# A change to a kernel

A Trainium2 kernel in raw Bass. Each change is traced through the code before it is run; then its result is given, and at the end why.

## The inputs

From the reference program:

~~~python
D_MODEL = 1024
BATCH = 1
SEQ = 512
DEPTH = 2
N_MIXERS = 2
N_A_LAYERS = (DEPTH + 1) // 2
N_B_LAYERS = DEPTH // 2
EPS = 1e-6
HG_HEADS = 6
HG_KDIM = 128
HG_VDIM = 128
HG_CHUNK = 64
HG_F = HG_HEADS * HG_KDIM
HG_V = HG_HEADS * HG_VDIM
MLA_HEADS = 6
MLA_Q_LORA = 384
MLA_KV_LORA = 256
MLA_NOPE = 128
MLA_ROPE = 64
MLA_QK = MLA_NOPE + MLA_ROPE
MLA_VDIM = 128
ROPE_THETA = 10000.0
Q_BLOCK = 128
MEM_LEN = 256
MEM_HEADS = 4
MEM_HDIM = 64
MEM_W = MEM_HEADS * MEM_HDIM
MIX_W = 768
OUT_W = MIX_W + MEM_W
HG_IN_W = 2 * HG_F + 2 * HG_V + MEM_W
MLA_IN_W = MLA_Q_LORA + MLA_KV_LORA + MLA_ROPE + MEM_W
D_FF = 2816
CONV_W = 3
DEPTH_2 = 1
CTX_LEN = 256
GRID_W = 64
W_CONV = 512
W_FNO = 512
N_FGROUPS = 4
N_HEADS = 8
HEAD_DIM = 64
W_ATTN = N_HEADS * HEAD_DIM
WIN_H = 8
WIN_W = 16
Q_BLOCK_W = 16
K_BLOCK_W = 2 * WIN_W
N_BRANCH = 3
NEG_INF = -1e30
D_IN = 4 * W_CONV + 2 * W_FNO + 4 * W_ATTN + N_BRANCH * D_MODEL
KV_LO = 4 * W_CONV + 2 * W_FNO + W_ATTN
def setup_inputs(seed=0):
    out = dict(first_inputs(seed))
    for name, value in second_inputs(seed + 1).items():
        if name != "x":
            out[name + "_2"] = value
    return out
def setup_inputs(seed=0):
    import zlib
    import numpy as np
    out = dict(_drawn_inputs(seed))
    spreads = {}
    factors = {'mix_norm_g': 3.416,
     'ffn_norm_g': 2.847,
     'mem_norm_g': 8.0,
     'mem_q_norm_g': 8.0,
     'mem_k_norm_g': 8.0,
     'conv_b': 2.941,
     'hg_lb_logits': 2.729,
     'hg_out_norm_g': 4.768,
     'mla_qa_norm_g': 8.0,
     'mla_kva_norm_g': 8.0,
     'mla_q_norm_g': 8.0,
     'mla_k_norm_g': 8.0,
     'ctx_2': 8.0,
     'c_ctx_2': 3.944,
     'norm_g_2': 5.454,
     'b_ada_2': 8.0,
     'b_in_2': 8.0,
     'b_conv_2': 64.0,
     'rpb_2': 200.0,
     'w_br_c_2': 2.769}
    for name, (base, spread) in spreads.items():
        noise = np.random.default_rng([zlib.crc32(name.encode()), seed]).standard_normal(out[name].shape)
        drawn = base * np.exp(spread * noise) if base else spread * noise
        out[name] = __import__('jax').numpy.asarray(drawn.astype(out[name].dtype))
    for name, factor in factors.items():
        out[name] = (out[name] * factor).astype(out[name].dtype)
    return out
~~~

## The kernel

This version passes the check below. Parts that the changes do not touch are left out, as marked.

~~~python
from contextlib import ExitStack
import numpy as np
import concourse.bass as bass
from concourse import mybir
from concourse.alu_op_type import AluOpType as ALU
F32, F32R, U32, I32 = mybir.dt.float32, mybir.dt.float32r, mybir.dt.uint32, mybir.dt.int32
ACT = mybir.ActivationFunctionType
AX = mybir.AxisListType.X
P, T, D, KC = 128, 512, 1024, 8
NMEM = 256
FF = 2816
FC = FF // P
# ... lines 13 to 37 left out
S_BF = S_GF + 4
S_O2 = S_BF + 2
# ... lines 40 to 65 left out
        self.eng, self.sem, self.n = eng, sem, 0
# ... lines 67 to 70 left out
def build(nc, dr, out):
    KB = 1024
    base = 16512
    RAW, WHI, WLO, HR, XT, CONST, SCR, WORK = (base + KB * k for k in (0, 16, 32, 48, 80, 96, 106, 118))
    def at(name, off, shape, dt=F32):
# ... lines 76 to 79 left out
    hh = at("hh", HR, [P, KC, T], F32R)
    hl = at("hl", HR + 16 * KB, [P, KC, T], F32R)
    xT = at("xT", XT, [P, KC, T])
# ... lines 83 to 91 left out
    sqacc, rstd = scr[:, 0, :], scr[:, 1, :]
    tb = [scr[:, 2, :], scr[:, 3, :]]
# ... lines 94 to 138 left out
    hh2, hl2 = w("hh2", 0, [P, KC, T], F32R), w("hl2", 16, [P, KC, T], F32R)
# ... lines 140 to 150 left out
    vtmp = w("vtmp", 76, [P, 2, D])
    ctok = hr("ctok", 0, [P, 2, D])
# ... lines 153 to 167 left out
    yT = hr("yT", 0, [P, KC, T])
    ytok = hr("ytok", 16, [P, 4, D])
    ps = nc.alloc_psum_tensor("ps", [P, 8, T], F32)
    def cc(name, a=0, n=None):
        return con[:, COFF[name] + a:COFF[name] + a + (n or dict(CON)[name])]
    def vv(name, j=0, n=1):
        return vec[:, VOFF[name] + j:VOFF[name] + j + n]
# ... lines 175 to 177 left out
    mod = small[:, 64:112]
    gsc = small[:, 112:128]
    chunk_decay = small[:, 128:152]
    rtok = rcol = small[:, 152:156]
# ... lines 182 to 184 left out
    with ExitStack() as ctx:
        def sem(name):
            return ctx.enter_context(nc.semaphore(name))
        raw_ready = [sem("raw_ready0"), sem("raw_ready1")]
        hi_ready, lo_ready = sem("hi_ready"), sem("lo_ready")
        used = sem("used")
        emptied = sem("emptied")
# ... lines 192 to 194 left out
        sq_ready, sq_added, sum_ready, rstd_ready = sem("sq_ready"), sem("sq_added"), sem("sum_ready"), sem("rstd_ready")
# ... lines 196 to 198 left out
        yn_ready, hn_sq, hn_mm, hn_rstd, hn_done = (sem(n) for n in ("yn_ready", "hn_sq", "hn_mm", "hn_rstd", "hn_done"))
# ... lines 200 to 218 left out
        m_mm, m_ev, m_sq, m_rs, m_r2, m_gain, m_rp = (sem(n) for n in ("m_mm", "m_ev", "m_sq", "m_rs", "m_r2", "m_gain", "m_rp"))
        g_sc, g_mx, g_ex, g_pn, g_tp, g_pt, g_pv = (sem(n) for n in ("g_sc", "g_mx", "g_ex", "g_pn", "g_tp", "g_pt", "g_pv"))
        q_act = sem("q_act")
        ctx_in, b_in, dft_in = sem("ctx_in"), sem("b_in"), sem("dft_in")
        vt_c, vt_tr, vt_ev = sem("vt_c"), sem("vt_tr"), sem("vt_ev")
        df_mm, df_ev, df_w = sem("df_mm"), sem("df_ev"), sem("df_w")
        warm_zero = sem("warm_zero")
        first_raw = [sem(f"first_raw{q}") for q in range(3)]
# ... lines 227 to 232 stand in the diff
        Q_MEM = 0
        Q_Y1 = Q_MEM + 16
        Q_CTX = Q_Y1 + 8
        Q_H2 = Q_CTX + 8
        Q_BC = Q_H2 + 8
        Q_BA = Q_BC + 4
        Q_BF = Q_BA + 4
        Q_M2 = Q_BF + 4
# ... lines 241 to 252 left out
        def sqbuf(i):
            return sqacc if i % 2 == 0 else sqx[:]
# ... lines 255 to 261 left out
        FLAT = sum(JOBS, ())
        def place(pr, k):
            return FLAT.index((pr, k))
        def taken(pr, k):
            return sum(j not in (5, 6, 8) for _, j in FLAT[:place(pr, k) + 1])
        def finished(pr, k):
            return sum(j not in (2, 6) for _, j in FLAT[:place(pr, k) + 1])
        def chunks(n):
# ... lines 270 to 275 stand in the diff
        def _(sp):
            def load_x(q):
                sp.dma_start(xtok[:, :, 256 * q:256 * q + 256],
                             dr["x"].rearrange("a (t p) d -> p (a t) d", p=P)[:, :, 256 * q:256 * q + 256]).then_inc(x_in[q], 16)
            def load(s, src):
                if s >= 2:
                    sp.wait_ge(lo_ready, s - 1)
                wd = src.shape[1]
# ... lines 284 to 315 left out
            for tt in range(4):
                sp.wait_ge((y_scd, y_sca)[tt % 2], tt // 2 + 1)
                sp.dma_start(out[0, tt * P:(tt + 1) * P, :], ytok[:, tt, :]).then_inc(out_done, 16)
            sp.wait_ge(out_done, 64)
        @block.tensor
        def _(pe):
            mm = nc.tensor.matmul
            def three(o, wsl, asl, K, moving_w=False):
                for k in range(K):
                    for n, (a, b) in enumerate(((0, 0), (0, 1), (1, 0))):
                        l, r = (wsl(a, k), asl(b, k)) if not moving_w else (asl(b, k), wsl(a, k))
                        last = mm(o, l, r, start=(k == 0 and n == 0), stop=(k == K - 1 and n == 2))
                return last
            def wv(par, cols, width=256, off=0, n=P):
                return lambda a, k: (whi, wlo)[a][:, par, k * cols + off:k * cols + off + n]
            acts = [hh, hl]
            def hv_(k0=0):
                return lambda a, k: acts[a][:, k0 + k, :]
            def first_slot(S, q, ready=split_done, act=None, order=range(8)):
                x = act or hv_()
                pe.wait_ge(lo_ready, S + 1)
                for j, k in enumerate(order):
                    pe.wait_ge(ready, q + j + 1)
                    for b in range(2):
                        o, w_ = ps[:, 2 * (S % 2) + b, :], wv(S % 2, 256, off=b * P)
                        mm(o, w_(0, k), x(0, k), start=(j == 0), stop=False)
                        mm(o, w_(0, k), x(1, k), start=False, stop=False)
                        last = mm(o, w_(1, k), x(0, k), start=False, stop=(j == 7))
# ... lines 344 to 403 left out
                    last = nc.tensor.transpose(ps[:, 4 + n % 2, tt * P:(tt + 1) * P], xtok[:, tt, n * P:(n + 1) * P], cc("ident"))
# ... lines 405 to 415 left out
            for k in range(8):
# ... lines 417 to 419 left out
                for b in range(2):
                    o, w_ = ps[:, b, :], wv(0, 256, off=b * P)
# ... lines 422 to 427 left out
            def norm_sum(n, b=7):
                if 0 < n < 4:
# ... lines 430 to 433 left out
                    mm(ps[:, b, :], onesr[:], sql[:], start=False, stop=True).then_inc(sum_ready, 1)
                    return
                pe.wait_ge(sq_added, 8 * n + 7)
                mm(ps[:, b, :], cc("ones"), sqacc, start=True, stop=False)
                pe.wait_ge(sq_ready, 8 * n + 8)
                mm(ps[:, b, :], cc("ones"), tb[1], start=False, stop=True).then_inc(sum_ready, 1)
            def out_slots(S, q, early=False, act=None, order=range(8)):
# ... lines 441 to 449 left out
                for b in range(2):
                    three(ps[:, 2 * (s % 2) + b, :], wv(s % 2, 256, off=b * P),
                          x, 8).then_inc((half_used, used)[b], 1)
            def out_part(s, j0, j1, order, ready, q, act):
                for j in range(j0, j1):
                    k = order[j]
                    pe.wait_ge(ready, q + j + 1)
                    for b in range(2):
                        o, w_ = ps[:, 2 * (s % 2) + b, :], wv(s % 2, 256, off=b * P)
# ... lines 459 to 462 left out
            def out_rest(S, order, ready, q, act):
# ... lines 464 to 473 left out
                for b in range(2):
                    three(ps[:, 2 * (s % 2) + b, :], wv(s % 2, 256, off=b * P), act, 8).then_inc((half_used, used)[b], 1)
# ... lines 476 to 483 left out
            for k in range(8):
                if k % 2 == 0:
                    pe.wait_ge(*((first_lo, k // 2 + 4) if k < 6 else (lo_ready, 2)))
                for b in range(2):
                    o, w_ = ps[:, 2 + b, :], wv(1, 256, off=b * P)
# ... lines 489 to 497 left out
            for n in range(4):
                pe.wait_ge(ev, 8 + n - 1)
                if n == 1:
                    pe.wait_ge(rstd_ready, 1)
                for j in range(4):
                    k, mt = 2 * n + j // 2, j % 2
                    last = nc.tensor.transpose(ps[:, 5 - n % 2, j * P:(j + 1) * P], mtok[:, mt, k * P:(k + 1) * P], cc("ident"))
# ... lines 505 to 507 left out
            mm(ps[:, 4, 0:NMEM], cc("ones"), msq[:, 2, :], start=True, stop=True).then_inc(sum_ready, 1)
# ... lines 509 to 520 left out
                    last = nc.tensor.transpose(ps[:, b, c:c + P], arow[:, j // 2, j % 2 * P:j % 2 * P + P], cc("ident"))
# ... lines 522 to 544 left out
                nc.tensor.transpose(ps[:, 6, tt:tt + 1], rstdn[0:1, tt * P:(tt + 1) * P], cc("ident")[0:1, 0:1])
# ... lines 546 to 604 left out
                    last = nc.tensor.transpose(ps[:, n % 2, c * P:(c + 1) * P], hk[:, n, c * P:(c + 1) * P], cc("ident"))
# ... lines 606 to 627 left out
            def head_sum(h):
# ... lines 629 to 633 left out
                mm(ps[:, 4 + h % 2, :], cc("ones"), sqbuf(h), start=True, stop=True).then_inc(ho_sum, 1)
# ... lines 635 to 648 left out
                        last = nc.tensor.transpose(ps[:, 6, (2 * e + c) * P:(2 * e + c + 1) * P], prm0[n % 2][:, e, c * P:(c + 1) * P], cc("ident"))
# ... lines 650 to 739 left out
            def job(pr, k):
# ... lines 741 to 765 left out
                elif k < 7:
                    for a_ in range(2):
                        tt = 2 * (k - 5) + a_
# ... lines 769 to 786 left out
                        last = nc.tensor.transpose(ps[:, bank, x * P:(x + 1) * P], rstd4[:, x * P:(x + 1) * P], cc("ident"))
# ... lines 788 to 838 left out
                last = nc.tensor.transpose(ps[:, 7, tt:tt + 1], rstd2[0:1, tt * P:(tt + 1) * P], cc("ident")[0:1, 0:1])
# ... lines 840 to 853 left out
                            last = nc.tensor.transpose(ps[:, 4 + e, c * P:(c + 1) * P], prm[(n - 1) % 2][:, e, c * P:(c + 1) * P], cc("ident"))
# ... lines 855 to 876 left out
                        last = nc.tensor.transpose(ps[:, n, j * P:(j + 1) * P], ctok[:, mt, k * P:(k + 1) * P], cc("ident"))
                    last.then_inc(tr, 1)
            def ctx_sum():
                pe.wait_ge(msq_added, 16)
                mm(ps[:, 6, 0:NMEM], cc("ones"), csq[:, 2, :], start=True, stop=True).then_inc(sum_ready, 1)
            ffn(S_U1, S_D1, 1, ctx_transposes, ctx_sum)
            def kv_ctx(s, b, k0=0, k1=8):
                o, w_ = ps[:, 4 + (s + 1) % 2, b * NMEM:(b + 1) * NMEM], wv(s % 2, 256, off=b * P)
# ... lines 885 to 896 left out
                    last = nc.tensor.transpose(ps[:, 6 + n % 2, i * P:(i + 1) * P], src, cc("ident"))
# ... lines 898 to 913 left out
            for u in range(2):
# ... lines 915 to 926 left out
                three(ps[:, 2 * (s % 2) + 1, :], wv(s % 2, 256, off=P), hv_(), 8).then_inc(used, 1)
# ... lines 928 to 953 left out
            for n in range(17):
# ... lines 955 to 958 left out
                if n:
                    for e in range(2):
# ... lines 961 to 964 left out
                        for c in range(4):
                            last = nc.tensor.transpose(ps[:, 6 + e, c * P:(c + 1) * P], pr2[:, e, c * P:(c + 1) * P], cc("ident"))
                        last.then_inc(w_tp, 1)
                if n < 16:
# ... lines 969 to 973 left out
                    wt = wv(s % 2, 256, off=m % 2 * P)
                    for k in range(4 * (n % 2), 4 * (n % 2) + 4):
                        mm(fill_bank(m), wt(0, k), hh2[:, k, :], start=(k == 0), stop=False)
                        mm(fill_bank(m), wt(0, k), hl2[:, k, :], start=False, stop=False)
                        last = mm(fill_bank(m), wt(1, k), hh2[:, k, :], start=False, stop=(k == 7))
# ... lines 979 to 989 left out
            def branch(S, q, xh, xl):
                pe.wait_ge(split_done, q + 4)
                for s in (S, S + 1):
                    pe.wait_ge(emptied, S - 1)
                    pe.wait_ge(lo_ready, s + 1)
                    for b in (2, 3, 0, 1):
                        if b == 0:
                            pe.wait_ge(emptied, S)
                        last = three(ps[:, 4 * (s - S) + b, :], wv(s % 2, 512, off=b * P),
# ... lines 999 to 1009 left out
            for n in range(8):
# ... lines 1011 to 1013 left out
                for i in range(2):
                    tt = 2 * q + i
                    last = mm(ps[:, 4 + n % 2, i * 256:(i + 1) * 256], fu[:, g, tt * P:(tt + 1) * P], dcc[:], start=True, stop=True)
# ... lines 1017 to 1029 left out
            def y_transposes(k):
                pe.wait_ge(yn_ready, k + 1)
                if 2 <= k < 6:
                    pe.wait_ge(y_ev, k - 1)
                bk = (4 if k < 6 else 0) + k % 2
                for tt in range(4):
                    last = nc.tensor.transpose(ps[:, bk, tt * P:(tt + 1) * P], yT[:, k, tt * P:(tt + 1) * P], cc("ident"))
                last.then_inc(y_tr, 1)
            pe.wait_ge(emptied, S_O2 - 1)
            first_slot(S_O2, Q_M2, order=Y2_ORDER)
            for s in (S_O2 + 1, S_O2 + 2):
                pe.wait_ge(emptied, s - 1)
                pe.wait_ge(lo_ready, s + 1)
                plain(s % 2).then_inc(used, 1)
                y_transposes(2 * (s - S_O2) - 2)
                y_transposes(2 * (s - S_O2) - 1)
# ... lines 1046 to 1064 stand in the diff
            def lo(s, i=None, wd=SLOT):
                n = s + 1 if i is None else 2 * i + (s + 1)
                pool.wait_ge(hi_ready, n)
                nc.gpsimd.tensor_tensor(wlo[:, s % 2, 0:wd], wraw[:, s % 2, 0:wd], whi[:, s % 2, 0:wd].bitcast(F32),
                                        ALU.subtract).then_inc(lo_ready, 1)
            def lo_many(s0, n, wd=SLOT):
                if n % 2:
                    lo(s0, wd=wd)
# ... lines 1073 to 1129 left out
            def bias(p):
                cb, hp = p // 4, p % 4
                off = (0, -8, -8, -16)[cb] + 16
                for e in range(2):
# ... lines 1134 to 1136 left out
                    nc.gpsimd.tensor_tensor(wbm[:, u % 4, :].rearrange("p (r c) -> p r c", c=32), wbias[:, :, 2 * hp + e, off:off + 32],
# ... lines 1138 to 1150 left out
        def _(act):
# ... lines 1152 to 1160 left out
            def conv(s, i=None, step=2):
# ... lines 1162 to 1169 left out
                A(whi[:, s % 2, 0:wd], wraw[:, s % 2, 0:wd], ACT.Copy).then_inc(hi_ready, 1)
            def conv_upto(n):
                while state["conv"] <= min(n, NS - 1):
                    conv(state["conv"])
                    state["conv"] += 1
            def hi(dst, src=None, wd=T):
                q = state["q"]
                act.wait_ge(t_ready, q + 1)
                A(dst, (src if src is not None else tb[q % 2])[:, 0:wd], ACT.Copy).then_inc(thi_ready, 1)
                state["q"] += 1
            def hi_x(g, k):
                A(hh[:, k, :], xT[:, k, :], ACT.Copy, scale=vv(g, k)).then_inc(nx_hi, 1)
            def squares(n, wait, ks=range(8)):
                for k in ks:
                    wait(k)
                    i = 8 * n + k
                    if i >= 2:
                        act.wait_ge(sq_added, i - 1)
                    A(tb[k % 2], xT[:, k, :], ACT.Square).then_inc(sq_ready, 1)
            def sum_hi(n):
                act.wait_ge(sq_added, 8 * n + 8)
                A(sqh[:], sqacc, ACT.Copy).then_inc(ns_hi, 1)
            def rnorm(i, src, dst, scale, eps):
                act.wait_ge(sum_ready, i + 1)
                link(A(dst, src, ACT.Ln, bias=eps, scale=scale))
                A(dst, dst, ACT.Exp, scale=-0.5).then_inc(rstd_ready, 1)
# ... lines 1196 to 1201 left out
            def first_piece(q):
                act.wait_ge(first_raw[q] if q < 3 else raw_ready[0], 16)
                A(whi[:, 0, 512 * q:512 * q + 512], wraw[:, 0, 512 * q:512 * q + 512], ACT.Copy).then_inc(
# ... lines 1205 to 1217 left out
            for q in range(4):
                A(whi[:, 1, 512 * q:512 * q + 512], wraw[:, 1, 512 * q:512 * q + 512], ACT.Copy).then_inc(
# ... lines 1220 to 1228 left out
            A(cspad[:, :, 0:2], vv("cc", 0, 16).rearrange("p (k c) -> p k c", c=2), ACT.Silu).then_inc(ada_cs, 1)
# ... lines 1230 to 1234 left out
            for n in range(8):
# ... lines 1236 to 1238 left out
                A(msq[:, n % 2, :], memT[:, n, :], ACT.Square).then_inc(msq_ready, 1)
# ... lines 1240 to 1252 left out
            def hn_sq_(r, tiles):
                for j, (wait, x) in enumerate(tiles):
# ... lines 1255 to 1259 left out
                    A(sqbuf(i), x, ACT.Square).then_inc(hn_sq, 1)
# ... lines 1261 to 1284 left out
            def keys_by_token(n):
                act.wait_ge(st_tr, n + 1)
                A(hkT[:, n, 0:3, :], ps[:, n % 2, 0:3 * P].rearrange("p (c k) -> p c k", k=P), ACT.Copy).then_inc(st_ta, 1)
# ... lines 1288 to 1292 left out
            def head_square(h):
# ... lines 1294 to 1296 left out
                A(sqbuf(h), ps[:, 2 + h % 2, :], ACT.Square).then_inc(ho_sq, 1)
            def head_hi(h):
                act.wait_ge(y_t, h + 1)
                A(oh0[:, h, :], ps[:, 4 + h % 2, :], ACT.Copy).then_inc(y_hi, 1)
            def mem_hi(hp):
                act.wait_ge(e_pv, 4 * hp + 4)
                A(oh0[:, 6 + hp, :], ps[:, 7, :], ACT.Copy).then_inc(y_hi, 1)
# ... lines 1304 to 1335 left out
            def out_proj(S, n, g=None):
                conv_upto(S + 1)
                conv_upto(S + 2)
                for j in range(4):
                    conv_upto(S + j + 1)
                    for k in (2 * j, 2 * j + 1):
                        i = 8 * n + k
                        if k == 6:
                            act.wait_ge(half_taken, n // 2 + 1)
# ... lines 1345 to 1348 left out
                        act.wait_ge(sq_added, i - 1)
                        A(tb[k % 2], xT[:, k, :], ACT.Square).then_inc(sq_ready, 1)
# ... lines 1351 to 1355 left out
            def ffn_up(S, layer):
# ... lines 1357 to 1360 left out
                with act.Fori(0, 11) as i:
                    for u in range(2):
# ... lines 1363 to 1375 left out
                        A(gh[:].rearrange("p c t -> p (c t)")[:, bass.ds((2 * i + u) * T, T)], scr[:, 2 * u, :],
                          ACT.Copy).then_inc(f_hi, 1)
                state["conv"] = S + 24
            def ffn_down(S, n, g=None, between=None):
                for k in range(8):
# ... lines 1381 to 1388 left out
                    act.wait_ge(sq_added, i - 1)
                    A(tb[k % 2], xT[:, k, :], ACT.Square).then_inc(sq_ready, 1)
# ... lines 1391 to 1402 left out
            def lat_hi(c):
                A(lh[:, c - 2, :], z1[:, c, :], ACT.Copy, scale=vv("qa", c - 2) if c < 5 else vv("kva", c - 5)).then_inc(nl_hi, 1)
            def hn_square(i, x):
                act.wait_ge(hn_mm, i - 1)
                A(sqbuf(i), x, ACT.Square).then_inc(hn_sq, 1)
# ... lines 1408 to 1433 left out
            A(sqk[0:64, :], z1[0:64, 7, :], ACT.Square).then_inc(krs, 1)
# ... lines 1435 to 1437 left out
            def squares_and_weights(pr, k):
                if k < 5:
# ... lines 1440 to 1443 left out
                    A(sqt[:, k, :], x, ACT.Square).then_inc(m_sq, 1)
# ... lines 1445 to 1448 left out
            def job(pr, k):
                if k in (5, 6):
# ... lines 1451 to 1455 left out
                    for a in range(2):
                        tt = 2 * (k - 5) + a
# ... lines 1458 to 1469 left out
            for n in range(22):
# ... lines 1471 to 1489 left out
                if 1 <= n < 21:
                    nch = chunks(n - 1)
                    for e in range(2):
# ... lines 1493 to 1495 left out
                        A(ptm[:, e, 0:nch, :], ps[:, 4 + e, 0:nch * P].rearrange("p (c t) -> p c t", t=P), ACT.Copy).then_inc(g_pt, 1)
# ... lines 1497 to 1517 left out
            def ctx_squares(n0):
                for n in range(n0, n0 + 2):
# ... lines 1520 to 1522 left out
                    A(csq[:, n % 2, :], ctxT[:, n, :], ACT.Square).then_inc(msq_ready, 1)
# ... lines 1524 to 1542 left out
            def values_by_column(j):
# ... lines 1544 to 1546 left out
                for cb in range(4):
                    src = wvr[:, j, :].rearrange("p (r c) -> p r c", c=64)[:, :, KCS[cb]:KCS[cb] + 32]
                    last = A(vtmp[:, j % 2, cb * 256:(cb + 1) * 256].rearrange("p (r c) -> p r c", c=32), src, ACT.Copy)
# ... lines 1550 to 1561 left out
            for n in range(17):
                if n:
                    for e in range(2):
# ... lines 1565 to 1568 left out
                        A(ptw[:, e, :, :], ps[:, 6 + e, :].rearrange("p (c t) -> p c t", t=P), ACT.Copy).then_inc(w_pt, 1)
# ... lines 1570 to 1605 left out
            for n in range(8):
                g, q = n // 2, n % 2
                act.wait_ge(df_mm, n + 1)
                A(xc[:, 2 * q:2 * q + 2, g, :], ps[:, 4 + n % 2, :].rearrange("p (a b) -> p a b", b=256), ACT.Copy,
# ... lines 1610 to 1621 left out
            conv_upto(S_BF + 1)
            for k in Y2_ORDER:
                if k == 1:
                    conv_upto(S_O2)
                hi(hh2[:, k, :])
            conv_upto(S_O2 + 1)
            conv_upto(S_O2 + 2)
            def y_out(k):
# ... lines 1630 to 1652 stand in the diff
            V = nc.vector
            TT, TS, STT = V.tensor_tensor, V.tensor_scalar, V.scalar_tensor_tensor
            link = Chain(dve, ch_dve)
            state = {"q": 0, "pend": None}
            V.memset(tb[0], 0.0).then_inc(warm_zero, 1)
            def flush():
                if state["pend"] is None:
                    return
# ... lines 1661 to 1664 left out
            def split(emit, dh, dl, src=None, wd=T):
                q = state["q"]
                t = (src if src is not None else tb[q % 2])[:, 0:wd]
# ... lines 1668 to 1673 left out
            def add_sq(n, k):
                i = 8 * n + k
                dve.wait_ge(sq_ready, i + 1)
                if k == 7 and n not in (1, 2, 3):
                    dve.wait_ge(sq_added, i)
                    dve.sem_inc(sq_added, 1)
                elif k:
                    dve.wait_ge(sq_added, i)
                    TT(sqacc, sqacc, tb[k % 2], ALU.add).then_inc(sq_added, 1)
                    if k == 7:
                        dve.wait_ge(ns_hi, n)
                        TT(sql[:], sqacc, sqh[:].bitcast(F32), ALU.subtract).then_inc(ns_lo, 1)
                else:
                    V.tensor_copy(sqacc, tb[k % 2]).then_inc(sq_added, 1)
            def add_msq(buf, n, k):
# ... lines 1689 to 1693 left out
                else:
                    V.tensor_copy(buf[:, 2, :], buf[:, k % 2, :]).then_inc(msq_added, 1)
            def lo_x(nx, g, k):
                dve.wait_ge(nx_hi, 8 * nx + k + 1)
                STT(out=hl[:, k, :], in0=xT[:, k, :], scalar=vv(g, k), in1=hh[:, k, :].bitcast(F32),
# ... lines 1699 to 1702 left out
            for n in range(8):
                dve.wait_ge(tr, n + 1)
                V.tensor_copy(xT[:, n, :], ps[:, 4 + n % 2, :]).then_inc(ev, 1)
                if n % 2 == 0:
                    q = n // 2
                    dve.wait_ge(*((first_hi, q + 1) if q < 3 else (hi_ready, 1)))
                    a = slice(512 * q, 512 * q + 512)
# ... lines 1710 to 1713 left out
            for q in range(4):
                dve.wait_ge(*((first_hi, q + 4) if q < 3 else (hi_ready, 2)))
                a = slice(512 * q, 512 * q + 512)
                TT(wlo[:, 1, a], wraw[:, 1, a], whi[:, 1, a].bitcast(F32), ALU.subtract).then_inc(first_lo if q < 3 else lo_ready, 1)
            for n in range(8):
                add_sq(0, n)
            def empty(s):
                dve.wait_ge(used, s + 1)
            def bank(s, b):
                return ps[:, 2 * (s % 2) + b, :]
            def copy(dst, src):
                return TS(dst, src, 1.0, None, ALU.mult)
            def hn_apply(r, ops):
                dve.wait_ge(hn_rstd, r + 1)
                for n, (dst, src, g) in enumerate(ops):
                    ins = STT(out=dst, in0=src, scalar=g, in1=rst(r), op0=ALU.mult, op1=ALU.mult)
# ... lines 1730 to 1743 left out
            def ada_rows(r):
                dve.wait_ge(ada_used, 2 * r + 2)
                V.tensor_copy(arow[:, 2 * r:2 * r + 2, :].rearrange("p a b -> p (a b)"), ps[:, 6 + r % 2, :]).then_inc(ada_row, 1)
# ... lines 1747 to 1751 left out
            dve.wait_ge(rstd_ready, 1)
            take_z0(0)
            for n in range(4):
                dve.wait_ge(tr, 8 + n + 1)
                V.tensor_copy(memT[:, 2 * n:2 * n + 2, :].rearrange("p a b -> p (a b)"), ps[:, 5 - n % 2, :]).then_inc(ev, 1)
# ... lines 1757 to 1768 left out
            dve.wait_ge(rstd_ready, 2)
# ... lines 1770 to 1781 left out
            def take_mem(l):
                s = S_M + 2 * l
                empty(s)
                V.tensor_copy((km0, km1)[l][:].rearrange("p a b -> p (a b)"), bank(s, 0)).then_inc(emptied, 1)
# ... lines 1786 to 1788 left out
                V.tensor_copy((vm0, vm1)[l][:].rearrange("p a b -> p (a b)"), bank(s + 1, 0)).then_inc(emptied, 1)
# ... lines 1790 to 1797 left out
            TS(gsc, mod[:, 16:32], 1.0, None, ALU.add).then_inc(mod_ready, 1)
# ... lines 1799 to 1823 left out
            TS(hk[:], hb[:], -1.0, 1.0, ALU.mult, ALU.add).then_inc(g_dve, 1)
# ... lines 1825 to 1828 left out
            for k in range(8):
                for n0, hf in enumerate(HALVES[k > 0]):
                    dve.wait_ge(lv_mm, 2 * k + n0 + 1)
                    if k == 0:
# ... lines 1833 to 1837 left out
                        STT(out=q, in0=q, scalar=SC, in1=hb[:, 3 * hf:3 * hf + 3, :], op0=ALU.mult, op1=ALU.mult).then_inc(lv_q, 1)
# ... lines 1839 to 1848 left out
                    V.copy_predicated(dst, msk.unsqueeze(1).to_broadcast([P, 12, n, h]), src).then_inc(lv_cp, 1)
# ... lines 1850 to 1857 left out
            def keys_by_token(n):
                dve.wait_ge(st_tr, n + 1)
                V.tensor_copy(hkT[:, n, 0:3, :], ps[:, n % 2, 0:3 * P].rearrange("p (c k) -> p c k", k=P)).then_inc(st_td, 1)
# ... lines 1861 to 1872 left out
            def gated(h):
# ... lines 1874 to 1879 left out
                TT(tb[h % 2], ps[:, 2 + h % 2, :], hgate[:, h, :], ALU.mult).then_inc(ho_u, 1)
            def head_norm(h):
# ... lines 1882 to 1884 left out
                STT(out=b, in0=tb[h % 2], scalar=vv("hgo"), in1=b, op0=ALU.mult, op1=ALU.mult).then_inc(y_t, 1)
# ... lines 1886 to 1897 left out
            for n in range(9):
                if n < 8:
                    c = 2 * (n % 2)
                    dve.wait_ge(e_sc, n + 1)
                    V.tensor_reduce(nmx[:, c:c + 2], ps[:, 0:2, 0:NMEM], AX, ALU.max, negate=True).then_inc(e_mx, 1)
# ... lines 1903 to 1906 left out
                if n < 8:
                    dve.wait_ge(e_ex, 2 * n + 2)
                    V.reciprocal(rc[:, c:c + 2], sm[:, c:c + 2]).then_inc(e_rc, 1)
# ... lines 1910 to 1914 left out
                if n:
# ... lines 1916 to 1918 left out
                    V.tensor_copy(ptm0[:].rearrange("p e c t -> p (e c t)"), ps[:, 6, :]).then_inc(e_pt, 1)
# ... lines 1920 to 1924 left out
            V.tensor_copy(onesr[:], cc("ones")).then_inc(ns_ones, 1)
            def round_slot(s):
                dve.wait_ge(used, s - 1)
                dve.wait_ge(sq_ready, sq_count[s])
                dve.wait_ge(raw_ready[s % 2], 16 * (s // 2 + 1))
                V.tensor_copy(whi[:, s % 2, :], wraw[:, s % 2, :]).then_inc(hi_ready, 1)
            sq_count = {S_O0 + 5: 16, S_D0 + 17: 24, S_O1 + 5: 32, S_D1 + 17: 40}
            def out_proj(S, n, gate=None, nx=None, g=None):
# ... lines 1933 to 1936 left out
                def update(s, k):
                    x = xT[:, k, :]
                    if gate is None:
                        return TT(x, x, bank(s, k % 2), ALU.add)
                    return STT(out=x, in0=bank(s, k % 2), scalar=gate(k), in1=x, op0=ALU.mult, op1=ALU.add)
                for j in range(3):
                    empty(S + j)
                    update(S + j, 2 * j)
                    update(S + j, 2 * j + 1).then_inc(emptied, 1)
# ... lines 1946 to 1950 left out
                dve.wait_ge(half_used, n // 2 + 1)
                update(S + 3, 6).then_inc(half_taken, 1)
                use(6)
                empty(S + 3)
                update(S + 3, 7).then_inc(emptied, 1)
# ... lines 1956 to 1959 left out
            def ffn_up(S, layer):
                cw = VOFF[f"cw{layer}"]
                b0 = 22 * layer
                dve.wait_ge(rstd_ready, 2 * layer + 3)
# ... lines 1964 to 2013 left out
            def angle(j):
# ... lines 2015 to 2022 left out
                TS(r_, r_, 3.1415925, -3.1415925, ALU.min, ALU.max).then_inc(rp_d, 1)
# ... lines 2024 to 2037 left out
            def job(pr, k):
# ... lines 2039 to 2047 left out
                elif k == 2:
# ... lines 2049 to 2052 left out
                    TS(rtmp[:, 0, :], mqr[:, pr, :], vv("qnr"), None, ALU.mult).then_inc(m_gain, 1)
# ... lines 2054 to 2068 left out
            def norm(n):
# ... lines 2070 to 2072 left out
                for e in range(2):
                    x = prm[n % 2][:, e, 0:wd]
                    TS(x, x, rc[:, c + e:c + e + 1], None, ALU.mult).then_inc(g_pn, 1)
            def two_rows(pr):
                dve.wait_ge(m_rs, pr + 1)
                STT(out=root2[:], in0=root2[:].bitcast(F32), scalar=cc("odd"), in1=rstd4, op0=ALU.mult, op1=ALU.add).then_inc(m_r2, 1)
            def take_y1(j):
                q = Q_Y1 + j
                dve.wait_ge(split_done, q - 1)
                copy(tb[q % 2], ps[:, 6 + j % 2, :]).then_inc(t_ready, 1)
            def low_y1(j):
# ... lines 2084 to 2086 left out
                TT(dl, tb[q % 2], dh.bitcast(F32), ALU.subtract).then_inc(split_done, 1)
            angle(0)
            dve.wait_ge(rstd_ready, 4)
# ... lines 2090 to 2108 left out
            TS(z1[:, 7, :], z1[:, 7, :], vv("knr"), None, ALU.mult).then_inc(m_gain, 1)
            job(0, 2)
            V.tensor_copy(identr[:], cc("ident"))
# ... lines 2112 to 2121 left out
            for n in range(20):
                wd, c = chunks(n) * P, 2 * (n % 2)
                dve.wait_ge(g_sc, n + 1)
                if n < 8:
                    V.tensor_reduce(nmx[:, c:c + 2], ps[:, 0:2, 0:wd], AX, ALU.max, negate=True).then_inc(g_mx, 1)
# ... lines 2127 to 2137 left out
                if n == 0:
                    dve.wait_ge(tok_mm, 1)
                    V.tensor_copy(rtok, ps[:, 7, 0:4]).then_inc(tok_ready, 1)
# ... lines 2141 to 2156 left out
            def norm_mod(i, src, rs, ks, c, dh, dl, wd, part=None):
                dve.wait_ge(rstd_ready, i)
# ... lines 2159 to 2164 left out
            def ctx_in():
                for n in range(4):
                    dve.wait_ge(tr, 12 + n + 1)
                    V.tensor_copy(ctxT[:, 2 * n:2 * n + 2, :].rearrange("p a b -> p (a b)"), ps[:, n, :]).then_inc(ev, 1)
# ... lines 2169 to 2224 left out
            def take_o(p):
                cb, hp = p // 4, p % 4
                dve.wait_ge(w_pv, p + 1)
                V.tensor_copy(wq[:, hp, cb * P:(cb + 1) * P], ps[:, 3, 0:P]).then_inc(w_o, 1)
            for n in range(18):
# ... lines 2230 to 2233 left out
                if n < 16:
                    dve.wait_ge(w_sc, n + 1)
                    for e in range(2):
# ... lines 2237 to 2240 left out
                        V.tensor_reduce(nmx[:, u % 4:u % 4 + 1], ps[:, 4 + e, :], AX, ALU.max, negate=True).then_inc(w_mx, 1)
                    for e in range(2):
# ... lines 2243 to 2247 left out
                        TS(pr2[:, e, :], ps[:, 4 + e, :], rc[:, u % 4:u % 4 + 1], None, ALU.mult).then_inc(w_pn, 1)
# ... lines 2249 to 2282 left out
            for j in range(4):
                s = S_A + 2 * j
                p_ = atmp[:, 0, :]
                empty(s)
                link(TS(atmp[:, 1, :], bank(s, 0), bcol(B_AC + j), None, ALU.add))
                STT(out=p_, in0=bank(s, 1), scalar=bcol(B_AX + j), in1=atmp[:, 1, :], op0=ALU.add, op1=ALU.mult).then_inc(emptied, 1)
                dve.wait_ge(emptied, s + 1)
                a = acc2[:, j % 2, :]
                link(TS(a, p_, vv("wc2", 4 + j), vv("bc2", j), ALU.mult, ALU.add))
                link(STT(out=a[:, 1:T], in0=p_[:, 0:T - 1], scalar=vv("wc2", j), in1=a[:, 1:T], op0=ALU.mult, op1=ALU.add))
                link(STT(out=a[:, 0:T - 1], in0=p_[:, 1:T], scalar=vv("wc2", 8 + j), in1=a[:, 0:T - 1], op0=ALU.mult, op1=ALU.add))
                empty(s + 1)
                link(STT(out=a, in0=bank(s + 1, 0), scalar=bcol(B_AB + j), in1=a, op0=ALU.add, op1=ALU.mult))
                TS(az[:, j % 2, :], bank(s + 1, 1), bcol(B_AZ + j), None, ALU.add).then_inc(emptied, 1)
# ... lines 2297 to 2301 left out
            for s in range(S_F, S_F + 4):
                j0 = s - S_F
                empty(s)
                for b in range(2):
                    j = 2 * (j0 % 2) + b
                    last = TS((fu, fz)[j0 // 2][:, j, :], bank(s, b), bcol((B_FU, B_FZ)[j0 // 2] + j), None, ALU.add)
                last.then_inc(emptied, 1)
            dve.wait_ge(df_ev, 8)
            re, im = slice(0, P), slice(P, 2 * P)
# ... lines 2311 to 2321 left out
            for j in range(3):
                empty(S_GF + j)
                for b in range(2):
                    last = TS(sig[:, 2 * j + b, :], bank(S_GF + j, b), bcol(B_GF + 2 * j + b), None, ALU.add)
# ... lines 2326 to 2331 left out
            empty(S_GF + 3)
            for b in range(2):
                last = TS(sig[:, 6 + b, :], bank(S_GF + 3, b), bcol(B_GF + 6 + b), None, ALU.add)
            last.then_inc(emptied, 1)
            dve.wait_ge(q_act, 18)
            for s in (S_BF, S_BF + 1):
                for n, b in enumerate((2, 3, 0, 1)):
# ... lines 2339 to 2341 left out
                    else:
                        empty(s)
# ... lines 2344 to 2349 left out
                    split(lambda t: TT(t, mm_[:, k, :], sig[:, k, :], ALU.add), hh2[:, k, :], hl2[:, k, :])
            flush()
            def update(s, k):
                return STT(out=xT[:, k, :], in0=bank(s, k % 2), scalar=mod[:, 32 + 2 * k:33 + 2 * k], in1=xT[:, k, :],
                           op0=ALU.mult, op1=ALU.add)
            def y_in(k):
                TS(yT[:, k, :], xT[:, k, :], vv("fin", k), None, ALU.mult).then_inc(yn_ready, 1)
            for j in range(3):
                s = S_O2 + j
                empty(s)
                update(s, 2 * j)
                update(s, 2 * j + 1).then_inc(emptied, 1)
                dve.wait_ge(emptied, s + 1)
                y_in(2 * j)
# ... lines 2364 to 2384 stand in the diff
    return np.ascontiguousarray(wm.reshape(K, P, n, cols).transpose(2, 1, 0, 3).reshape(n, P, K * cols))
def padded(a):
    return np.concatenate([a, np.zeros((a.shape[0], P, SLOT - a.shape[2]), a.dtype)], axis=2) if a.shape[2] < SLOT else a
def paired(wm, a, b, n):
    x = wm[:, a:a + n * P].reshape(-1, n, 1, P)
    y = wm[:, b:b + n * P].reshape(-1, n, 1, P)
    return slots(np.concatenate([x, y], axis=2).reshape(-1, 2 * n * P), 8, 256)
def down(wm):
# ... lines 2393 to 2395 left out
def constants():
    c = {n: np.zeros((P, k), np.float32) for n, k in CON}
    c["ones"][:] = 1
    c["ident"][:] = np.eye(P)
# ... lines 2400 to 2419 left out
    c["e1"][:], c["e64"][:], c["e192"][:] = EPS, 64 * EPS, 192 * EPS
    return np.concatenate([c[n] for n, _ in CON], axis=1)
def layout(i):
# ... lines 2423 to 2454 left out
    v["bin"], v["bada"], v["ng2"], v["fin"] = columns(i["b_in_2"][0]), columns(i["b_ada_2"][0]), columns(i["norm_g_2"][0]), columns(i["final_g_2"])
# ... lines 2456 to 2482 left out
~~~

## The check

Each version is built for the chip and then run in the instruction-level simulator with its race detector on. The run must end, and the outputs must be finite and agree with the reference within bounds. A version can fail by a data race, a semaphore race, a deadlock, NaN or inf, wrong values, a read of memory that it has not written, or a refusal by the build. The simulator fills memory that was never written with NaN and refuses most reads of bytes that still belong to an earlier tile.

## Change 1, to the kernel above

~~~diff
--- before.py
+++ after.py
@@ -227,6 +227,7 @@
         first_hi, first_lo, g_in = sem("first_hi"), sem("first_lo"), sem("g_in")
         ns_hi, ns_lo, ns_ones = sem("ns_hi"), sem("ns_lo"), sem("ns_ones")
         half_used, half_taken = sem("half_used"), sem("half_taken")
+        q_mm, q_up = sem("q_mm"), sem("q_up")
         y_tr, y_ev, out_done = sem("y_tr"), sem("y_ev"), sem("out_done")
         br_mm, y_scd, y_sca = sem("br_mm"), sem("y_scd"), sem("y_sca")
         block = ctx.enter_context(nc.Block())
@@ -270,6 +271,8 @@
             return 2 if n < 8 else (n - 8) % 4 + 1
         def ctx_part(k):
             return scr[:, 1, NMEM * (k % 2):NMEM * (k % 2) + NMEM]
+        def quarter_bank(a, b):
+            return 2 * ((S_O2 + 3 + a) % 2) + b
         def fill_bank(m):
             return ps[:, m % 3, :]
         @block.sync
@@ -1046,19 +1049,41 @@
             s = S_O2 + 3
             pe.wait_ge(emptied, s - 1)
             pe.wait_ge(lo_ready, s + 1)
-            three(ps[:, 2 * (s % 2), :], wv(s % 2, 256), hv_(), 8).then_inc(half_used, 1)
+            def quarter(a, b, k0, k1):
+                o, w_, t = ps[:, quarter_bank(a, b), 0:256], wv(s % 2, 256, off=b * P), slice(256 * a, 256 * a + 256)
+                for k in range(k0, k1):
+                    mm(o, w_(0, k), hh2[:, k, t], start=(k == 0), stop=False)
+                    mm(o, w_(0, k), hl2[:, k, t], start=False, stop=False)
+                    last = mm(o, w_(1, k), hh2[:, k, t], start=False, stop=(k == 7))
+                return last
+            def last_transposes(a):
+                pe.wait_ge(yn_ready, 2 * a + 8)
+                for k in range(2):
+                    for t in range(2):
+                        tt = 2 * a + t
+                        last = nc.tensor.transpose(ps[:, 6 - a, (2 * k + t) * P:(2 * k + t + 1) * P], yT[:, 6 + k, tt * P:(tt + 1) * P],
+                                                   cc("ident"))
+                last.then_inc(y_tr, 1)
+            quarter(0, 0, 0, 8).then_inc(q_mm, 1)
             y_transposes(4)
+            quarter(0, 1, 0, 8).then_inc(q_mm, 1)
             y_transposes(5)
-            three(ps[:, 2 * (s % 2) + 1, :], wv(s % 2, 256, off=P), hv_(), 8).then_inc(used, 1)
-            y_transposes(6)
-            pe.wait_ge(sq_added, 8 * 5 + 7)
+            quarter(1, 0, 0, 5)
+            last_transposes(0)
+            pe.wait_ge(sq_added, 8 * 5 + 8)
+            for t in range(2):
+                last = mm(ps[:, 7, t:t + 1], sqacc[:, t * P:(t + 1) * P], cc("ones", 0, 1), start=True, stop=True)
+            last.then_inc(sum_ready, 1)
+            quarter(1, 0, 5, 8).then_inc(q_mm, 1)
+            quarter(1, 1, 0, 8).then_inc(q_mm, 1)
             pe.wait_ge(y_ev, 6)
-            for tt in range(4):
-                mm(ps[:, 4 + tt, 0:1], sqacc[:, tt * P:(tt + 1) * P], cc("ones", 0, 1), start=True, stop=False)
-            y_transposes(7)
-            pe.wait_ge(sq_ready, 8 * 5 + 8)
-            for tt in range(4):
-                last = mm(ps[:, 4 + tt, 0:1], tb[1][:, tt * P:(tt + 1) * P], cc("ones", 0, 1), start=False, stop=True)
+            pe.wait_ge(sq_added, 8 * 5 + 9)
+            for t in range(2):
+                mm(ps[:, quarter_bank(0, t), 0:1], sqacc[:, (2 + t) * P:(3 + t) * P], cc("ones", 0, 1), start=True, stop=False)
+            last_transposes(1)
+            pe.wait_ge(sq_ready, 8 * 5 + 10)
+            for t in range(2):
+                last = mm(ps[:, quarter_bank(0, t), 0:1], tb[1][:, (2 + t) * P:(3 + t) * P], cc("ones", 0, 1), start=False, stop=True)
             last.then_inc(sum_ready, 1)
         @block.gpsimd
         def _(pool):
@@ -1630,23 +1655,35 @@
                 act.wait_ge(y_tr, k + 1)
                 A(ytok[:, :, k * P:(k + 1) * P], ps[:, (4 if k < 6 else 0) + k % 2, :].rearrange("p (a b) -> p a b", b=P),
                   ACT.Copy).then_inc(y_ev, 1)
-            for j in range(4):
+            for j in range(3):
                 conv_upto(S_O2 + j + 1)
-                if j == 3:
-                    nc.scalar.preload_act_table_set("natural_log_exp_and_others")
                 for k in (2 * j, 2 * j + 1):
-                    if k == 6:
-                        act.wait_ge(half_taken, 3)
-                    else:
-                        act.wait_ge(emptied, S_O2 + j + 1)
+                    act.wait_ge(emptied, S_O2 + j + 1)
                     act.wait_ge(sq_added, 40 + k - 1)
                     A(tb[k % 2], xT[:, k, :], ACT.Square).then_inc(sq_ready, 1)
-                    for m in {3: (0, 1), 5: (2, 3), 6: (4, 5), 7: (6,)}.get(k, ()):
+                    for m in {3: (0, 1), 5: (2, 3)}.get(k, ()):
                         y_out(m)
-            rnorm(7, ps[:, 4:8, 0], rcol, 1.0 / D, cc("e1"))
-            act.wait_ge(rstd_ready, 8)
-            act.wait_ge(y_ev, 8)
-            for tt in (1, 3):
+            conv_upto(S_O2 + 4)
+            nc.scalar.preload_act_table_set("natural_log_exp_and_others")
+            for a in range(2):
+                cols = slice(256 * a, 256 * a + 256)
+                for b in range(2):
+                    act.wait_ge(q_up, 2 * a + b + 1)
+                    act.wait_ge(sq_added, 45 + b)
+                    A(tb[b][:, cols], xT[:, 6 + b, cols], ACT.Square).then_inc(sq_ready, 1)
+                    if a == 0:
+                        y_out(4 + b)
+                if a == 0:
+                    act.wait_ge(y_tr, 7)
+                    A(ytok[:, 0:2, 6 * P:8 * P].rearrange("p t (k c) -> p t k c", c=P),
+                      ps[:, 6, :].rearrange("p (k t c) -> p t k c", t=2, c=P), ACT.Copy).then_inc(y_ev, 1)
+                    rnorm(7, ps[:, 7, 0:2], rcol[:, 0:2], 1.0 / D, cc("e1"))
+                else:
+                    q = quarter_bank(0, 0)
+                    rnorm(8, ps[:, q:q + 2, 0], rcol[:, 2:4], 1.0 / D, cc("e1"))
+                act.wait_ge(rstd_ready, 8 + a)
+                act.wait_ge(y_ev, 7 + a)
+                tt = 2 * a + 1
                 A(ytok[:, tt, :], ytok[:, tt, :], ACT.Copy, scale=rcol[:, tt:tt + 1]).then_inc(y_sca, 1)
         @block.vector
         def _(dve):
@@ -2364,21 +2401,26 @@
                 y_in(2 * j + 1)
                 add_sq(5, 2 * j)
                 add_sq(5, 2 * j + 1)
-            dve.wait_ge(half_used, 3)
-            update(S_O2 + 3, 6).then_inc(half_taken, 1)
-            dve.wait_ge(half_taken, 3)
-            y_in(6)
-            add_sq(5, 6)
-            empty(S_O2 + 3)
-            update(S_O2 + 3, 7).then_inc(emptied, 1)
-            dve.wait_ge(emptied, S_O2 + 4)
-            y_in(7)
-            add_sq(5, 7)
-            dve.wait_ge(y_tr, 8)
-            V.tensor_copy(ytok[:, :, 7 * P:8 * P], ps[:, 1, :].rearrange("p (a b) -> p a b", b=P)).then_inc(y_ev, 1)
-            dve.wait_ge(rstd_ready, 8)
-            dve.wait_ge(y_ev, 8)
-            for tt in (0, 2):
+            for a in range(2):
+                cols = slice(256 * a, 256 * a + 256)
+                for b in range(2):
+                    k, n = 6 + b, 2 * a + b
+                    dve.wait_ge(q_mm, n + 1)
+                    STT(out=xT[:, k, cols], in0=ps[:, quarter_bank(a, b), 0:256], scalar=mod[:, 32 + 2 * k:33 + 2 * k], in1=xT[:, k, cols],
+                        op0=ALU.mult, op1=ALU.add).then_inc(q_up, 1)
+                    dve.wait_ge(q_up, n + 1)
+                    TS(yT[:, k, cols], xT[:, k, cols], vv("fin", k), None, ALU.mult).then_inc(yn_ready, 1)
+                    if n < 3:
+                        dve.wait_ge(sq_ready, 46 + n + 1)
+                        dve.wait_ge(sq_added, 46 + n)
+                        TT(sqacc[:, cols], sqacc[:, cols], tb[b][:, cols], ALU.add).then_inc(sq_added, 1)
+                if a:
+                    dve.wait_ge(y_tr, 8)
+                    V.tensor_copy(ytok[:, 2:4, 6 * P:8 * P].rearrange("p t (k c) -> p t k c", c=P),
+                                  ps[:, 5, :].rearrange("p (k t c) -> p t k c", t=2, c=P)).then_inc(y_ev, 1)
+                dve.wait_ge(rstd_ready, 8 + a)
+                dve.wait_ge(y_ev, 7 + a)
+                tt = 2 * a
                 TS(ytok[:, tt, :], ytok[:, tt, :], rcol[:, tt:tt + 1], None, ALU.mult).then_inc(y_scd, 1)
 def slots(wm, K, cols):
     n = wm.shape[1] // cols
~~~

### Trace

1. Hunks in order.
 - Semaphores `q_mm`, `q_up` are added.
 - `quarter_bank(a, b)` is added: a=0 gives the two banks of slot S_O2+3, a=1 those of slot S_O2+2.
 - PE: the last slot becomes four 256-column quarters. `last_transposes(a)` uses bank 6, then bank 5. Sums go to bank 7, then to `quarter_bank(0, t)`.
 - ACT: the j==3 trip becomes two column halves, with an evacuation of bank 6 and `rnorm(7)`, `rnorm(8)`.
 - DVE: half updates of xT, yT and sqacc; an evacuation of bank 5; tiles 0 and 2 scaled. `half_used`, `half_taken`, `used` and `emptied` lose their last increments.

2. Removed increments. Who still waits for them? `half_used` 3, `half_taken` 3, `empty(S_O2 + 3)` and `emptied` S_O2+4 are all removed in the same diff. The remaining printed waits on the half semaphores use `n // 2 + 1` in the earlier out_proj. Nothing printed is stranded.

3. Quarter banks on PE. `pe.wait_ge(emptied, s - 1)` is S_O2+2, so slot S_O2+1, which had the parity of S_O2+3, is empty and quarters (0,0) and (0,1) may write. Quarters (1,b) write the banks of S_O2+2, which need `emptied` S_O2+3, and no such wait is printed before them. Does anything order it? `y_transposes(4)` precedes them and waits `yn_ready` 5. DVE raises that in `y_in(4)`, after `dve.wait_ge(emptied, s + 1)` = S_O2+3. The order is carried.

4. Accumulation groups. `quarter(1, 0, 0, 5)` stays open while PE writes banks 6 and 7, then `quarter(1, 0, 5, 8)` resumes with start false. By the Trainium skill's PSUM page, a `first_mm` clears bits only in its own bank and quadrants, so those starts leave the open group alone. Each quarter has its own bank, starts at k=0 and stops at k=7. Operands are hh2 and hl2, columns 256a to 256a+255, with weight offset b*P, so the product is the same as before, split by tokens. In bank 7 two one-column groups each start and stop. The second clears bits, but the same page says data remain, so column 0 survives.

5. `q_mm` and `q_up`. PE raises q_mm to 1, 2, 3, 4 in the order (0,0), (0,1), (1,0), (1,1). DVE waits n+1 with n=2a+b. After the update q_up is n+1, and DVE waits for it before `TS(yT...)`, so the same-engine read is ordered. ACT waits 2a+b+1. The numbers agree.

6. `yn_ready`. Six come from y_in, then 7, 8, 9, 10. `last_transposes` waits 8 for a=0 and 10 for a=1. Column blocks tt=0,1 need both chunks of the first half, which exist at 8; tt=2,3 exist at 10.

7. Squares. Earlier norms leave sq_ready and sq_added at 40; ACT's squares of chunks 0..5 take sq_ready to 46 and add_sq(5, 0..5) takes sq_added to 46.
 - a=0,b=0: ACT waits sq_added 45, the last reader of tb[0], and raises sq_ready to 47. DVE waits 47 and sq_added 46, giving 47.
 - a=0,b=1: waits 46, the reader of tb[1]; sq_ready 48, sq_added 48.
 - a=1,b=0: waits only 45 and writes tb[0][:, 256:512]. Could DVE still be reading tb[0]? Its n=0 add reads 0:256 only, and add_sq(5,4) finished at 45. Disjoint bytes. sq_ready 49, sq_added 49.
 - a=1,b=1: sq_ready 50, and no add.

8. Sums. The first waits sq_added 48, when sqacc[:, 0:256] holds all eight chunks. DVE's n=2 add writes columns 256 and up, not those being read. The second waits 49, reads columns 256 to 511 with seven chunks, then adds tb[1] after sq_ready 50. Each token gets eight chunks once. Its output banks held quarters (0,0) and (0,1), whose DVE reads precede sq_added 49. sum_ready becomes 8, then 9; rnorm(7) waits 8 and rnorm(8) waits 9; rstd_ready is 8, then 9. Both reads and destinations are [P, 2].

9. Transposes and evacuations. y_tr is 6 after y_transposes(5), then 7, then 8. ACT runs y_out(0..3) in the loop, y_out(4) and y_out(5) in the first half, so y_ev is 6; bank 6 gives 7. PE waits y_ev 6 before overwriting bank 5, which y_out(5) read. Bank 4 and bank 5 reuse for k=4,5 keeps y_ev 3 and 4. Transposes store blocks (2k+t); the views `(k t c) -> t k c` put chunk 6+k at ytok columns 768+128k of tile 2a+t. The layout matches.

10. Could DVE's y_ev increment arrive as the seventh and satisfy a wait early? DVE first waits y_ev 7 at the end of a=0, before its a=1 evacuation. ACT alone makes 1 to 7, DVE the eighth. No ambiguity.

11. Bank sharing between engines. DVE reads quarter (0,0) while PE writes bank 4 and quarter (0,1); ACT reads bank 6 while PE is in 7 or a quarter bank; DVE reads bank 5 while PE writes quarter_bank(0, t). All are distinct banks. The earlier readers of banks 6 and 7 in the branch part are partly left out; the bank 6 write waits yn_ready 8, far past the DVE splits and, through sq_ready 47, past ACT's earlier work.

12. Deadlock walk. PE quarter(0,0), DVE n=0 update, ACT square, DVE add; PE y_transposes(4) needs y_ev 3, already available before ACT's last part. PE then reaches last_transposes(0) on yn_ready 8 and the first sum on sq_added 48, both made before DVE blocks on rstd_ready 8. ACT gets y_tr 7 and sum_ready 8. DVE proceeds; quarter(1,0) gives q_mm 3; ACT gives 49, DVE adds 49, PE goes on. DVE n=3 needs only q_mm 4, already issued ahead of that PE wait. yn_ready 10 frees last_transposes(1), and sq_ready 50 frees the final sum. No cycle.

13. Scaling and stores. DVE scales tiles 0, 2 and ACT tiles 1, 3, with y_scd and y_sca reaching 1 then 2 as SP expects. ACT writes rcol[:, 2:4] and DVE reads rcol[:, 0:1] for tile 0: disjoint. Each tile waits y_ev 7 or 8 for its last chunks. PSUM is touched only by PE, ACT and DVE. conv_upto(S_O2 + 3) already runs at j=2, so slot S_O2+3 is still converted.

14. Weighing. No fault followed. The riskiest new access is quarter (1,0) writing the banks of S_O2+2, closed by `pe.wait_ge(yn_ready, k + 1)` in y_transposes(4). Next is the half-tile reuse of tb[0], closed by disjoint columns. The forecast is that the version passes; the residual risk lies in left-out lines.

Verdict before the run: it passes the check (chance of passing: 90 in 100).

### Result

The version passed the check. It also gave the right result on a Trainium2 chip.

## Why change 1 passed

A near version read memory that it had not written, or went out of bounds:

~~~text
RuntimeError: Attempt to read data for sbuf tensor hh_52 (id: 9) accessed memory that's potentially conflicting with
  - yT_162 (line 76, 
~~~

From that version to this one:

~~~diff
--- before.py
+++ after.py
@@ -1053,7 +1053,7 @@
                 o, w_, t = ps[:, quarter_bank(a, b), 0:256], wv(s % 2, 256, off=b * P), slice(256 * a, 256 * a + 256)
                 for k in range(k0, k1):
-                    mm(o, w_(0, k), hh[:, k, t], start=(k == 0), stop=False)
-                    mm(o, w_(0, k), hl[:, k, t], start=False, stop=False)
-                    last = mm(o, w_(1, k), hh[:, k, t], start=False, stop=(k == 7))
+                    mm(o, w_(0, k), hh2[:, k, t], start=(k == 0), stop=False)
+                    mm(o, w_(0, k), hl2[:, k, t], start=False, stop=False)
+                    last = mm(o, w_(1, k), hh2[:, k, t], start=False, stop=(k == 7))
                 return last
             def last_transposes(a):
~~~

The version holds most narrowly at the operands of `quarter`: `mm(o, w_(0, k), hh2[:, k, t], ...)`, `hl2[:, k, t]` and again `hh2`. The split before this projection fills `hh2` and `hl2` (`hh2[:, k, :], hl2[:, k, :]`), placed by `w("hh2", 0, ...)` and `w("hl2", 16, ...)`. The other pair is at HR: `hh` at offset 0 and `hl` at 16 KiB. The output tiles are `yT = hr("yT", 0, ...)` and `ytok = hr("ytok", 16, ...)`. The body of `hr` is left out, but the message confirms the first overlap.

DVE runs `y_in(0)` to `y_in(5)` in the trips before the last slot, so by the last quarters `yT` already holds chunks 0 to 5 over the bytes of `hh`. The near version read `hh[:, k, t]` and `hl[:, k, t]`. The simulator refused the read: `hh` "potentially conflicting with" `yT`. A refusal over `hl` and `ytok` is likely too, but the message shown does not name that pair.

The deciding rule comes from the check and the message: the simulator refuses most reads of bytes that still belong to another tile, the read of `hh` in `quarter` among them. The replaced code used `hv_()` over `acts`, printed as `[hh, hl]`; since that kernel passes, `acts` is likely rebound to the second pair in lines left out. No chip run of the near version is shown.

The banks also hold: quarters (1,b) are ordered by `yn_ready` 5 in `y_transposes(4)`, which follows `emptied` S_O2+3.

The trace in hindsight. The trace found no fault and none occurred, but its closing reasons leave out the near version's risk. Step 4 names `hh2` and `hl2` and says "the product is the same as before"; it never asks which bytes `yT` and `ytok` cover. That sentence also rests on a guess about left-out lines, since the printed `acts` is `[hh, hl]`. Step 3 decides the quarter banks correctly, and the counts recompute: sq_added 46 to 49, sq_ready 46 to 50, yn_ready 8 and 10, y_ev 7 and 8. Step 11 leaned on partly unseen earlier readers of banks 6 and 7; the pass settles that doubt for the simulator, and the right result on the chip agrees.

To carry over. When a change replaces a helper that selects operands with explicit tile names, check the address of each named tile against output tiles already being written, and check that the named tile is the one the latest producer filled.
